# A change to a kernel

A Trainium2 kernel in raw Bass. Each change is traced through the code before it is run; then its result is given, and at the end why.

## The inputs

From the reference program:

~~~python
D_MODEL = 1024
BATCH = 1
SEQ = 256
DEPTH = 2
MEM_LEN = 256
HEAD_DIM = 64
LRU_WIDTH = 256
LRU_BLOCKS = 4
LRU_BLOCK = LRU_WIDTH // LRU_BLOCKS
CONV_WIDTH = 4
LRU_C = 8.0
FOX_HEADS = 8
FOX_WIDTH = FOX_HEADS * HEAD_DIM
RET_HEADS = 4
RET_WIDTH = RET_HEADS * HEAD_DIM
MIX_WIDTH = LRU_WIDTH + FOX_WIDTH + RET_WIDTH
SPLIT_SIZES = (LRU_WIDTH, LRU_WIDTH, FOX_WIDTH, FOX_WIDTH, FOX_WIDTH, FOX_HEADS, RET_WIDTH, RET_WIDTH, RET_WIDTH, RET_WIDTH)
IN_WIDTH = sum(SPLIT_SIZES)
CROSS_HEADS = 4
CROSS_HEAD_DIM = D_MODEL // CROSS_HEADS
D_FF = ((8 * D_MODEL + 3 * 256 - 1) // (3 * 256)) * 256
Q_BLOCK = 128
RET_CHUNK = 128
ROPE_THETA = 10000.0
EPS = 1e-6
DEPTH_2 = 1
D_MIX = D_MODEL
N_HEADS = 8
N_KV_HEADS = 2
D_ATTN = N_HEADS * HEAD_DIM
D_KV = N_KV_HEADS * HEAD_DIM
WINDOW = 128
BLOCK = 128
D_GMLP = D_MIX - D_ATTN
CHUNK = 128
N_GMLP_GROUPS = 8
GMLP_GROUP_DIM = D_GMLP // N_GMLP_GROUPS
D_IN = D_ATTN + 2 * D_KV + 2 * D_GMLP
N_EXPERTS = 16
CAPACITY_FACTOR = 2
def setup_inputs(seed=0):
    out = dict(first_inputs(seed))
    for name, value in second_inputs(seed + 1).items():
        if name != "x":
            out[name + "_2"] = value
    return out
def setup_inputs(seed=0):
    import zlib
    import numpy as np
    out = dict(_drawn_inputs(seed))
    spreads = {}
    factors = {'b_rg': 8.0,
     'b_ig': 8.0,
     'post_ffn_g': 3.208,
     'b_ada_2': 6.329,
     'norm_pre_mix_2': 3.564,
     'norm_post_mix_2': 4.075,
     'sink_2': 64.0,
     'sgu_ln_g_2': 21.609,
     'sgu_ln_b_2': 200.0,
     'b_s_2': 5.673,
     'norm_out_attn_2': 5.071,
     'norm_out_gmlp_2': 5.338,
     'norm_post_ffn_2': 4.462}
    for name, (base, spread) in spreads.items():
        noise = np.random.default_rng([zlib.crc32(name.encode()), seed]).standard_normal(out[name].shape)
        drawn = base * np.exp(spread * noise) if base else spread * noise
        out[name] = __import__('jax').numpy.asarray(drawn.astype(out[name].dtype))
    for name, factor in factors.items():
        out[name] = (out[name] * factor).astype(out[name].dtype)
    return out
~~~

## The kernel

This version passes the check below. Parts that the changes do not touch are left out, as marked.

~~~python
from contextlib import ExitStack
import math
import numpy as np
import concourse.bass as bass
from concourse import mybir
F32 = mybir.dt.float32
I32 = mybir.dt.int32
F32R = mybir.dt.float32r
ALU = mybir.AluOpType
ACT = mybir.ActivationFunctionType
AX = mybir.AxisListType
EPS = 1e-6
# ... lines 13 to 19 left out
    for _n, _k in (("pre_mix", 8), ("pre_cross", 8), ("pre_ffn", 8), ("conv_w", 8), ("conv_b", 2),
                   ("b_rg", 2), ("b_ig", 2), ("lam", 2)):
        _col(f"{_n}{_l}", _k)
# ... lines 23 to 28 stand in the diff
    c = np.zeros((128, NCONST), np.float32)
    p = np.arange(128)
    c[:, 0:128] = np.eye(128)
    c[:, C_MASK + 128:C_MASK + 256] = np.where(p[None, :] <= p[:, None], 0.0, NEG)
    gamma = np.log1p(-np.exp2(-5.0 - np.arange(4)))
    diff = p[None, :] - p[:, None]
    for h in range(4):
        own = np.where(diff >= 0, np.exp(gamma[h] * np.maximum(diff, 0)), 0.0) / 8
        c[:, C_DEC + 384 * h:C_DEC + 128 + 384 * h] = own
        c[:, C_DEC + 128 + 384 * h:C_DEC + 256 + 384 * h] = np.exp(gamma[h] * (diff + 128)) / 8
        c[:, C_DEC + 256 + 384 * h:C_DEC + 384 + 384 * h] = own
    for t in range(2):
        d = np.abs(128 * t + p[:, None] - np.arange(256)[None, :])
# ... lines 42 to 48 stand in the diff
class Signals:
    def __init__(self, nc, ctx):
        self.nc, self.ctx, self.sems, self.count, self.value, self.first = nc, ctx, {}, {}, {}, True
# ... lines 52 to 55 left out
    def up(self, family, *key, by=1):
        n = self.count[family] = self.count.get(family, 0) + by
        assert ((family, *key) not in self.value) if self.first else self.value[(family, *key)] == (family, n), (family, key)
        self.value[(family, *key)] = (family, n)
        return self.sem(family), by
    def step(self, family):
        self.count[family] = self.count.get(family, 0) + 1
        return self.sem(family), 1
# ... lines 64 to 67 left out
    def at(self, *name):
        family, n = self.value.get(name, (name[0], 1)) if self.first else self.value[name]
        return self.sem(family), n
# ... lines 71 to 75 left out
class Banks:
# ... lines 77 to 81 left out
    def take(self, name, hold):
        i = self.next % 4
        while i in self.held.values():
            i = (i + 1) % 4
        self.next = i + 1
        self.n[i] += 1
        self.uses[name] = (i, self.n[i])
        if hold:
            self.held[name] = i
        return i, self.n[i]
# ... lines 92 to 110 left out
class Beside:
# ... lines 112 to 115 left out
    def step(self, n=1):
        for _ in range(n):
            for jobs in self.lanes:
                if jobs:
                    try:
                        next(jobs[0])
                    except StopIteration:
                        jobs.pop(0)
# ... lines 124 to 133 stand in the diff
    return ap.rearrange("p a b -> p (a b)")
def two(ap):
    return ap.rearrange("p (a b) -> p a b", a=2)
def part(pair, *ix):
    return [x[ix] for x in pair]
def memory(nc, ctx):
    M = Memory()
    def sb(name, shape, dt=F32, at=ctx):
        return at.enter_context(nc.sbuf_tensor(name, shape, dt))
    M.PS = ctx.enter_context(nc.psum_tensor("PS", [128, 8, 512], F32))
# ... lines 144 to 150 stand in the diff
    J1 = C1[:, NCONST + 512:NCONST + 512 + 3584]
    M.ID = M.CST[:, 0:128]
    M.XN, M.GA = (N1[:, 2048 * i:2048 * i + 2048].rearrange("p (a b) -> p a b", a=2) for i in range(2))
    M.PP = [J1[:, 512 * i:512 + 512 * i] for i in range(3)]
    M.PQ = [J1[:, 1536 + 512 * i:2048 + 512 * i] for i in range(2)]
    M.JK = J1[:, 2560:3584]
    M.DG, M.D2, M.D3 = (M.JK[:, 256 * i:256 * i + 256] for i in range(1, 4))
    M.TEMP = [M.JK[:, 256 * i:256 * i + 256] for i in range(4)]
    M.SQ = M.JK[:, 256:768]
    M.PT = sb("PT", [128, PC["n"]])
    M.X = sb("X", [128, 2, 1024])
    M.WR = sb("WR", [128, 8, 16])
    M.T = sb("T", [128, 288])
    M.CSN = sb("CSN", [128, 4, 32])
    M.WF = sb("WF", [128, 8, 8])
    M.ONE = sb("ONE", [128, 8], F32R)
    M.FH, M.FL = (sb(n, [128, 64], F32R)[:, 0:64].rearrange("p (a b) -> p a b", a=8) for n in ("FH", "FL"))
    with ExitStack() as first:
        M.S = sb("S", [128, 10240], F32, first)
        M.BD = sb("BD", [128, 4, 128], F32, first)
        M.MEM = [sb(n, [128, 8, 256], F32R, first) for n in ("MEMh", "MEMl")]
        M.HT = [sb(n, [128, 8, 256], F32R, first) for n in ("HTh", "HTl")]
        M.W = sb("W", [128, 2048 * NW], F32, first)
        M.SLOT = [M.W[:, 2048 * i:2048 * i + 2048] for i in range(NW)]
        M.SLOT = M.SLOT[-1:] + M.SLOT[:-1]
        M.WH = [sb(f"WH{i}", [128, 2048], F32R, first) for i in (1, 0)][::-1]
# ... lines 177 to 183 stand in the diff
    M.WRG, M.FOLD, M.LC, M.LP = BD[:, 0:144], BD[:, 144:160], M.WF[:, :, :].rearrange("p a b -> p (a b)")[:, 0:16], M.DG
# ... lines 185 to 194 stand in the diff
        if len(shape) == 2:
# ... lines 196 to 202 stand in the diff
    M.LX = view(5120, 2, 259)
    M.RQ, M.RK, M.RV, M.RG = (view(6144 + 512 * i, 2, 256) for i in range(4))
    M.QR, M.KR, M.S1 = view(8192, 2, 256), view(8704, 2, 256), view(9216, 2, 256)
    M.R1, M.R2 = (v.rearrange("p (t h f) -> p t h f", t=2, h=4) for v in (M.DG, M.D2))
    M.ZF = [v[0:8, :] for v in (M.DG, M.D2, M.D3, M.JK[:, 0:256])]
    M.CN = M.MX[0][0:72, 6, :]
    M.ANG = M.S[:, 9728:9792].rearrange("p (t f) -> p t f", t=2)
# ... lines 210 to 215 stand in the diff
    M.AS = [M.AK[:, :, 32 * i:32 * i + 32] for i in range(4)]
    M.AW = [view(3072 + 2048 * i, 8, 256) for i in range(2)]
    M.K2, M.V2 = view(1024, 2, 256), view(1536, 2, 128)
    M.VG, M.UG = view(1792, 2, 512), view(2816, 2, 512)
    M.G1, M.G2 = view(3840, 2, 512), view(4864, 2, 512)
    M.WS, M.LN = view(5888, 8, 128), view(6912, 2, 512)
    M.AT, M.GM = view(7936, 2, 512), view(8960, 2, 512)
    M.HD = [view(4096 + 704 * i, 704) for i in range(2)]
    M.HH = [view(5504 + 704 * i, 22, 32) for i in range(2)]
    M.SG = [view(6912 + 256 * i, 256) for i in range(2)]
    M.R4 = view(7424, 2, 128)
    M.DN = [view(8192 + 1024 * i, 2, 512) for i in range(2)]
    M.small, at = {}, 0
    for name, n in (("mhalf", 1), ("warm", 1), ("zero", 1), ("ss4", 4), ("ms", 2), ("rs", 2), ("rs2", 2), ("spl", 4),
                    ("sp1", 4), ("sp2", 4), ("sp3", 4), ("sp4", 4), ("sp5", 4), ("hb", 8), ("cs", 8), ("MT", 32),
                    ("gs", 16), ("bf", 2), ("snk", 8), ("nmx", 16), ("mxx", 16), ("sms", 16), ("rcp", 16), ("esk", 16),
# ... lines 232 to 237 stand in the diff
    up, at, same, M = C.sig.up, C.sig.at, C.sig.same, C.M
    PS, HT, MX, MEM, X, S = M.PS, M.HT, M.MX, M.MEM, M.X, M.S
# ... lines 240 to 242 left out
    def take(name, hold=False):
        i, k = C.banks.take(name, hold)
        if k > 1:
            e.wait_ge(C.sig.sem(f"bank{i}"), k - 1)
        return PS[:, 4 + i, :]
    def free(*use):
        return C.free(use)
    def drop(name):
        C.banks.held.pop(name)
    def mm(o, l, r, start, stop):
        return e.matmul(o, l, r, start=start, stop=stop, skip_group_check=True)
# ... lines 254 to 263 left out
    def proj_t(name, l, n, src, to, off=0, norm=None):
        m, u = unit(name, l, "cols", n, off)
        ps = two(take(to, hold=True))
        for j in range(2):
            for k in range(8):
                if norm and j == 0:
                    e.wait_ge(*at("biased_low", k) if norm == ("mix2",) else at("lo", norm, k))
# ... lines 271 to 277 left out
    def proj_r(name, l, n, src, to, off=0):
        m, u = unit(name, l, "cols", n, off)
        ps = two(take(to, hold=True))
# ... lines 281 to 289 left out
    def y_unit(name, l, n, src, y, of=None, start=False, last=False):
# ... lines 291 to 324 left out
    def busy(name, n):
        use = ("busy", *name)
        ps = take(use)
        for _ in range(n):
            ins = mm(ps[:, 0:256], M.ID, M.CST[:, 0:256], True, True)
        ins.then_inc(*C.freed(*use))
# ... lines 331 to 371 left out
        ps, acc, ones = take(("ada", n)), products(i, M), M.CST[:, C_ONES:C_ONES + 128]
        if sec in (2, 5):
            ins = mm(ps[:, 0:256], ones, acc, True, True)
        elif sec in (3, 4):
# ... lines 376 to 634 left out
    def second():
# ... lines 636 to 665 left out
        def turned(h):
            P = M.PP[h % 3]
            e.wait_ge(*(at("pt_out", "second", h - 1) if h else at("yfree", "ffn", 1, 1, 0)))
            e.wait_ge(*at("exp", "second", h))
# ... lines 670 to 673 left out
            ins.then_inc(*up("pt", "second", h))
        def values(c):
            e.wait_ge(*(at("o2_out", 2 * c - 1) if c else at("yfree", "ffn", 1, 1, 1)))
            e.wait_ge(*at("pt_out", "second", 2 * c + 1))
# ... lines 678 to 684 left out
            ins.then_inc(*up("pv", "second", 2 * c + 1))
# ... lines 686 to 715 left out
        ps = take(("lc",))
        e.wait_ge(*at("wr"))
        e.wait_ge(*at("gs"))
# ... lines 719 to 742 left out
    def turn_x(t):
        e.wait_ge(*at("x", "mix2", t, 1))
# ... lines 745 to 750 left out
        ps = take(("lgp", t))
# ... lines 752 to 763 left out
    ps = take(("lg",))
    for t in range(2):
        e.wait_ge(*free("lgp", t))
        ins = mm(ps[:, 16 * t:16 * t + 16], M.LP[:, 128 * t:128 * t + 128], M.FOLD, True, True)
    ins.then_inc(*up("full", "lg"))
    aff = M.small["aff"]
    busy(("exp", 2), 3)
    ps = take(("aff_t",))
    e.wait_ge(*at("aff"))
# ... lines 773 to 794 stand in the diff
        i = place(C.loads)
        e.wait_ge(*at(f"b{i}", C.loads))
        C.loads += 1
        return M.BIG[i]
    def pair():
# ... lines 800 to 808 stand in the diff
        ins.then_inc(*up("chunk", C.loads - 1))
    def spare(name):
# ... lines 811 to 815 left out
    def turn_gates(ex):
        ps = spare(("sg", ex))
# ... lines 818 to 820 left out
        ins.then_inc(*up("full", "sg", ex))
    def scatter(ex, hf):
        e.wait_ge(*at(f"dn{hf}", ex))
        e.wait_ge(*free("sg", ex))
        for t in range(2):
            ps = spare(("scat", ex, hf, t))
            mm(ps, M.SG[ex % 2][:, 128 * t:128 * t + 128], M.DN[ex % 2][:, hf, :], True, True).then_inc(
                *up("full", "scat", ex, hf, t))
    def carry(ex, t):
        e.wait_ge(*at("hidden", ex, 1))
        for hf in range(2):
            e.wait_ge(*free("scat", ex - 1, hf, t))
            mm(PS[:, 2 * t + hf, :], M.ID, M.YA[:, t, 512 * hf:512 * hf + 512], True, False)
    def scatter_last(ex):
        e.wait_ge(*free("sg", ex))
        for t in range(2):
            for hf in range(2):
                if t == 0:
                    e.wait_ge(*at(f"dn{hf}", ex))
                mm(PS[:, 2 * t + hf, :], M.SG[ex % 2][:, 128 * t:128 * t + 128], M.DN[ex % 2][:, hf, :], False, True).then_inc(
# ... lines 841 to 855 left out
    def down(ex, i):
# ... lines 857 to 860 left out
        for hf in range(2):
# ... lines 862 to 873 left out
            elif i == 3:
                ins.then_inc(*up("down4", ex, 0))
        if i == 3:
            same(("down4", ex, 1), ("chunk", C.loads - 1))
# ... lines 878 to 895 stand in the diff
                        e.wait_ge(*at("hidden" if m else "gate", ex - 1, 1))
# ... lines 897 to 918 stand in the diff
                down(ex, i)
            for hf in range(2):
# ... lines 921 to 930 left out
def scalar_program(e, C):
    up, at, M, K = C.sig.up, C.sig.at, C.M, C.M.small
    PS, HT, MX, MEM, X = M.PS, M.HT, M.MX, M.MEM, M.X
    beside = Beside()
    step, now, free, freed = C.sig.step, C.sig.now, C.free, C.freed
# ... lines 936 to 941 left out
    def high(m):
# ... lines 943 to 945 left out
        e.activation(M.WH[m % 2][:, :], M.SLOT[m % NW], ACT.Copy).then_inc(*up("high", m))
# ... lines 947 to 962 left out
    def full(*use):
        e.wait_ge(*at("full", *use))
        i, _ = C.banks.uses[use]
        return PS[:, 4 + i, :]
# ... lines 967 to 972 left out
    def scaled(name, src=X, dst=M.XN1):
        for t in range(2):
            e.wait_ge(*at("rstd", name, t))
            e.activation(dst[:, t, 512:1024], src[:, t, 512:1024], ACT.Copy, scale=K["rs"][:, t:t + 1]).then_inc(
                *up("scaled_second", name, t))
    def turning(name, dst, first, chunks, gain):
        for k0 in range(0, chunks, 2):
            ps = two(full("turn", name, k0))
            for k in (k0, k0 + 1):
                g = 1.0 if gain is None else gain[:, k:k + 1]
                e.activation(dst[0][:, first + k, :], ps[:, k - k0, :], ACT.Identity, scale=g).then_inc(*up("hi", name, k))
# ... lines 984 to 991 left out
    def normed(name, gain):
        for k in range(8):
            e.wait_ge(*at("turned_in", *name, k % 4))
            if k >= 4:
                e.wait_ge(*at("lo", name, k - 4))
            e.activation(HT[0][:, k, :], two(PS[:, k % 4, :])[:, k // 4, :], ACT.Identity, scale=gain[:, k:k + 1]).then_inc(
# ... lines 998 to 1007 left out
    def post_squares(y, src=None):
        for t in range(2):
            for h in range(2):
# ... lines 1011 to 1014 left out
                e.activation(M.SQ, i, ACT.Square, scale=1.0 / 32, accum_out=K["ss4"][:, 2 * t + h:2 * t + h + 1]).then_inc(
                    *up("ysq", *y, t, h))
    def fill_out(l, kind, n):
        if kind == "k":
            e.activation(M.CK[:, 2 * n:2 * n + 2, :], two(full("k", l, n)), ACT.Copy).then_inc(*freed("k", l, n))
        else:
            e.activation(M.CV[:, :, 256 * n:256 * n + 256], two(full("v", l, n)), ACT.Copy).then_inc(*freed("v", l, n))
# ... lines 1022 to 1172 left out
        ps = two(full("rg", l))
        e.wait_ge(*at("rot", l, 0, 1))
        e.activation(M.S1, ps, ACT.Tanh, scale=0.5).then_inc(*up("rg_tanh", l))
# ... lines 1176 to 1257 left out
    e.activation(K["warm"], K["zero"], ACT.Square).then_inc(*step("act_step"))
# ... lines 1259 to 1276 left out
    def second():
# ... lines 1278 to 1280 left out
        for k0 in (0, 4):
            for k in (k0 + 2, k0 + 3):
                e.wait_ge(*at("turned_in", "mix2", k % 4))
                if k >= 4:
                    e.wait_ge(*at("biased_low", k - 4))
                e.activation(M.TEMP[k % 4], two(PS[:, k % 4, :])[:, k // 4, :], ACT.Identity, scale=K["gs"][:, k:k + 1],
                             bias=K["MT"][:, k:k + 1]).then_inc(*C.sig.step("act_step"))
            for k in range(k0, k0 + 4):
                e.wait_ge(*(now("act_step") if k % 4 > 1 else at("biased", k)))
                e.activation(HT[0][:, k, :], M.TEMP[k % 4], ACT.Copy).then_inc(*up("hi", ("mix2",), k))
        def q_out(n):
            e.activation(M.QT[:, 2 * n:2 * n + 2, :], two(full("q2", n)), ACT.Copy, scale=0.125).then_inc(*freed("q2", n))
        def scores(h):
            P = M.PP[h % 3]
            e.wait_ge(*at("nmx", "second", h))
# ... lines 1296 to 1298 left out
            e.activation(K["esk"][:, 2 * h:2 * h + 2], K["nmx"][:, 2 * h:2 * h + 2], ACT.Exp, bias=K["snk"][:, h:h + 1]).then_inc(
                *up("exp", "second", h))
        def turned(h):
            e.wait_ge(*at("pt", "second", h))
            if h >= 2:
                e.wait_ge(*at("pv", "second", h - 2))
            e.activation(M.PQ[h % 2], PS[:, 2, :], ACT.Copy).then_inc(*up("pt_out", "second", h))
            if h == 7:
                C.sig.same(("yfree", "heads2", 1, 0), ("pt_out", "second", h))
        def step(i, between=None, *args):
            if 2 <= i < 10:
                turned(i - 2)
            if between:
                between(*args)
            if i < 8:
                scores(i)
# ... lines 1315 to 1317 left out
        def gelu_square(name, n):
            y, t1, _ = gelu_views(name, n)
            e.activation(y, two(full(name + "g", n)), ACT.Copy).then_inc(*freed(name + "g", n))
# ... lines 1321 to 1324 left out
        def gelu_tanh(name, n):
            _, t1, t2 = gelu_views(name, n)
            e.wait_ge(*at("gelu_poly", name, n))
            e.activation(t2, t1, ACT.Tanh, scale=float(np.sqrt(2 / np.pi))).then_inc(*up("gelu_tanh", name, n))
# ... lines 1329 to 1331 left out
        ps = full("kv2")
        e.wait_ge(*at("k2"))
        e.activation(M.V2, two(ps[:, 256:512]), ACT.Copy).then_inc(*freed("kv2"))
# ... lines 1335 to 1347 left out
        def half_scaled(name, src, rs):
            e.wait_ge(*at("rstd", name, 0))
            e.activation(src[:, 0, :], src[:, 0, :], ACT.Copy, scale=rs[:, 0:1]).then_inc(*up("scaled_second", name, 0))
        e.wait_ge(*at("gated2", 0))
# ... lines 1352 to 1359 left out
        unit()
        unit()
# ... lines 1362 to 1401 stand in the diff
def vector_program(e, C):
    up, at, M, K = C.sig.up, C.sig.at, C.M, C.M.small
    PS, HT, MX, MEM, X = M.PS, M.HT, M.MX, M.MEM, M.X
    beside = Beside()
    now, free, freed, same = C.sig.now, C.free, C.freed, C.sig.same
# ... lines 1407 to 1412 left out
    def step():
        return C.sig.step("dve_step")
    def own():
        e.wait_ge(*now("dve_step"))
    def ts(o, i, s1, s2, o1, o2=None):
        return e.tensor_scalar(o, i, s1, None, o1) if o2 is None else e.tensor_scalar(o, i, s1, s2, o1, o2)
    def stt(o, a, s, b, o1, o2):
        return e.scalar_tensor_tensor(out=o, in0=a, scalar=s, in1=b, op0=o1, op1=o2)
    def low(m):
        i = m % 2
        e.wait_ge(*at("high", m))
        e.tensor_tensor(M.WL[i][:, :], M.SLOT[m % NW], M.WH[i][:, :].bitcast(F32),
                        ALU.subtract).then_inc(*up("low", m))
        done.add(m)
    def low_half(m, p):
        i, c = m % 2, slice(1024 * p, 1024 * p + 1024)
        e.wait_ge(*at("high", m))
        e.tensor_tensor(M.WL[i][:, c], M.SLOT[m % NW][:, c], M.WH[i][:, c].bitcast(F32),
                        ALU.subtract).then_inc(*(up("low", m) if p else up("low", m, "half")))
# ... lines 1432 to 1452 left out
    def full(*use):
        e.wait_ge(*at("full", *use))
        i, _ = C.banks.uses[use]
        return PS[:, 4 + i, :]
    def mean_square(name, ready, t, out):
        e.wait_ge(*ready)
        stt(K["ms"][:, t:t + 1], K["ss4"][:, 2 * t:2 * t + 1], EPS, K["ss4"][:, 2 * t + 1:2 * t + 2], ALU.add, ALU.add).then_inc(
            *up(out, *name, t))
    def norm_head(name, src=X, dst=M.XN1, together=False, between=None):
# ... lines 1462 to 1466 left out
        for t in range(2):
            if not together:
                mean_square((name,), at("sq", name, t, 1), t, "ms")
            e.wait_ge(*at("rstd", name, t))
            ts(dst[:, t, 0:512], src[:, t, 0:512], K["rs"][:, t:t + 1], None, ALU.mult).then_inc(*up("scaled_first", name, t))
    def normed(name, gain):
        for k in range(8):
            e.wait_ge(*at("hi", name, k))
            stt(HT[1][:, k, :], two(PS[:, k % 4, :])[:, k // 4, :], gain[:, k:k + 1], HT[0][:, k, :].bitcast(F32), ALU.mult, ALU.subtract).then_inc(
# ... lines 1476 to 1497 left out
    def post_norm(y, gain, src=None, tmp=M.TMP, between=None, before_sum=None):
        for t in range(2):
            if t and between:
                between()
            for h in range(2):
                if h:
                    mean_square(y, at("ysq", *y, t, 1), t, "pms")
                else:
                    e.wait_ge(*at("ysq", *y, t, 0))
                c = slice(512 * h, 512 * h + 512)
                i = PS[:, 2 * t + h, :] if src is None else src[:, t, c]
                g = gain[:, c]
                e.tensor_tensor(tmp[:, t, c], i, g, ALU.mult).then_inc(*up("yfree", *y, t, h))
            if t and before_sum:
                before_sum()
            e.wait_ge(*at("prs", *y, t))
            for h in range(2):
                c = slice(512 * h, 512 * h + 512)
                e.wait_ge(*at("yfree", *y, t, h))
                stt(X[:, t, c], tmp[:, t, c], K["rs2"][:, t:t + 1], X[:, t, c], ALU.mult, ALU.add).then_inc(*up("x", *y, t, h))
# ... lines 1518 to 1539 left out
        ps, sec, j = PS[:, 4 + i, :], n // 4, n % 4
# ... lines 1541 to 1550 left out
        stt(o, i, 1.0 if sec in (1, 4) else 0.0, b, ALU.add, ALU.add).then_inc(*freed("ada", n))
# ... lines 1552 to 1599 left out
        e.tensor_copy(K["amx"], K["posf"].bitcast(I32)).then_inc(*step())
# ... lines 1601 to 1667 left out
            e.tensor_tensor_scan(ZF[0], ZF[2], K["zero"][0:8, :].broadcast_to([8, 256]), 0.0, ALU.add, ALU.add).then_inc(*step())
# ... lines 1669 to 1723 left out
        ps = two(full("lx", l))
# ... lines 1725 to 1812 left out
        ps = two(full("rg", l))
# ... lines 1814 to 1911 left out
        ins = e.tensor_copy(M.ONE[64 * i:64 * i + 64, :], M.ID[0:64, 0:8])
# ... lines 1913 to 1929 left out
    def second():
        nonlocal here
        e.wait_ge(*free("ada", 23))
        e.tensor_tensor(K["gs"][:, 0:8], par("npm2", 0, 8), K["MT"][:, 8:16], ALU.mult)
        e.tensor_tensor(K["gs"][:, 8:16], par("npf2", 0, 8), K["MT"][:, 24:32], ALU.mult).then_inc(*up("gs"))
# ... lines 1935 to 1990 left out
        def gelu_out(name, n):
            y, _, t2 = gelu_views(name, n)
            e.wait_ge(*at("gelu_tanh", name, n))
            stt(y, t2, 1.0, y, ALU.add, ALU.mult).then_inc(*up("gelu", name, n))
# ... lines 1995 to 2004 left out
        def layer_norm():
            e.wait_ge(*at("ln_rs"))
            ts(K["rs"], K["rs"], 0.5, None, ALU.mult).then_inc(*step())
            own()
            for t in range(2):
                v = M.VG[:, t, :]
                ts(v, v, K["mv"][:, 2 * t:2 * t + 1], K["rs"][:, t:t + 1], ALU.subtract, ALU.mult).then_inc(*up("ln_c", t))
        unit()
        unit()
        e.wait_ge(*at("gb", "mix2"))
        e.tensor_tensor(M.GA[:, 0, :], M.GA[:, 0, :], M.GB, ALU.mult).then_inc(*up("ga_mix"))
        ps = full("kv2")
# ... lines 2017 to 2044 left out
        def spatial(t):
            ps = full("sgu", t)
            e.tensor_tensor(M.GM[:, t, :].rearrange("p (g c) -> p g c", g=8), ps.rearrange("p (g c) -> p g c", g=8),
                            par("b_s", 0, 8).unsqueeze(2).broadcast_to([128, 8, 64]), ALU.add).then_inc(*freed("sgu", t))
        def gated(t):
# ... lines 2050 to 2052 left out
            stt(o, o, 0.5, M.UG[:, t, :], ALU.mult, ALU.mult).then_inc(*up("gated2", t))
# ... lines 2054 to 2057 left out
        def half_scaled(name, src, rs):
            e.wait_ge(*at("rstd", name, 1))
            ts(src[:, 1, :], src[:, 1, :], rs[:, 1:2], None, ALU.mult).then_inc(*up("scaled_first", name, 1))
# ... lines 2061 to 2065 left out
        e.wait_ge(*at("gated2", 1))
# ... lines 2067 to 2074 left out
        ts(K["amx"][:, 0:1], K["ss4"][:, 1:2], 1.0 / 512, EPS, ALU.mult, ALU.add).then_inc(*up("ms", ("at",), 0))
        half_scaled(("at",), M.AT, K["rs"])
        e.tensor_copy(M.LC, full("lc")[:, 0:16]).then_inc(*freed("lc"))
        run_all(turning(("gm",), MX, 4, 4, par("nog2", 0, 4)))
        unit()
        run_all(turning(("at",), MX, 0, 4, par("noa2", 0, 4)))
# ... lines 2081 to 2086 stand in the diff
        unit()
        unit()
# ... lines 2089 to 2100 stand in the diff
            *freed("x_t", 1, a))
        if a == 0:
            mean_square((("exp",),), at("sq", ("exp",), 1, 1), 1, "ms")
    e.tensor_copy(M.LP[:, 128:256], full("lgp", 1)[:, 0:128]).then_inc(*freed("lgp", 1))
    lg, aff = full("lg"), K["aff"]
    for t in range(2):
        e.wait_ge(*at("rstd", ("exp",), t))
        c = slice(16 * t, 16 * t + 16)
        ins = stt(aff[:, c], lg[:, c], K["rs"][:, t:t + 1], M.LC, ALU.mult, ALU.add)
    ins.then_inc(*freed("lg"))
    e.wait_ge(*free("lg"))
# ... lines 2112 to 2118 stand in the diff
    for t in range(2):
# ... lines 2120 to 2127 stand in the diff
        e.max(m8, src).then_inc(*step())
        own()
        e.match_replace(wk, m8, src, -1.0).then_inc(*(step() if i else freed("aff_t")))
        if i:
            own()
        else:
# ... lines 2134 to 2157 stand in the diff
            o, g, u = M.HD[e2][:, 352 * hf:352 * hf + 352], PS[:, hf, 0:352], PS[:, 2 + hf, 0:352]
            e.wait_ge(*at("h_tanh", ex, hf))
            stt(o, o, 1.0, g, ALU.add, ALU.mult).then_inc(*up("gate", ex, hf))
            e.wait_ge(*at("gate", ex, hf))
            e.wait_ge(*at("gu", ex, 1))
            stt(o, o, 0.5, u, ALU.mult, ALU.mult).then_inc(*up("hidden", ex, hf))
        if ex >= 2:
# ... lines 2165 to 2170 stand in the diff
                e.tensor_copy(M.DN[e2][:, 1, :], PS[:, 5, :]).then_inc(*up("dn1", ex))
            for t in range(2 if ex < 15 else 0):
                o = M.YA[:, t, 512 * hf:512 * hf + 512]
                e.wait_ge(*at("full", "scat", ex, hf, t))
                i, _ = C.banks.uses[("scat", ex, hf, t)]
# ... lines 2176 to 2178 left out
                else:
                    e.wait_ge(*free("scat", ex - 1, hf, t))
# ... lines 2181 to 2183 left out
def gpsimd_program(e, C):
    up, at, M, K, D = C.sig.up, C.sig.at, C.M, C.M.small, C.D
    free = C.free
    def power(o, i, n):
        return e.tensor_tensor(o, i, K["mhalf"] if n == 1 else K["mhalf"].broadcast_to([128, n]), ALU.pow)
    def rstd(name, rs=K["rs"], ms=K["ms"]):
        for t in range(2):
            e.wait_ge(*at("ms", name, t))
            power(rs[:, t:t + 1], ms[:, t:t + 1], 1).then_inc(*up("rstd", name, t))
# ... lines 2193 to 2196 left out
    def gain(row, *to):
        e.dma_start(M.GB, row.broadcast_to([128, 1024])).then_inc(*up("gb", *to, by=16))
    e.memset(K["mhalf"], -0.5)
    e.memset(K["zero"], 0.0)
    e.memset(flat(M.BD[:, :, :]), 0.0).then_inc(*up("set"))
    e.wait_ge(*at("set"))
    for l in range(2):
        rstd(("mix", l))
        e.wait_ge(*at("lo", ("mix", l), 7))
        e.dma_start(M.WF[:, :, :], D["w_in"][l][:, 2048:2056].rearrange("(k p) n -> p k n", p=128)).then_inc(*up("wf", l, by=16))
        for g, wg in enumerate(("w_rg", "w_ig")):
            for c in range(2):
                for h in range(2):
                    key = (l,) if (g, c, h) == (1, 1, 1) else (l, g, c, h)
                    e.dma_start(M.BD[64 * h:64 * h + 64, 2 * g + c, 64 * h:64 * h + 64], D[wg][l, 2 * c + h]).then_inc(
                        *up("bd", *key, by=16))
        if l == 0:
            e.dma_start(M.WR[:, :, :], D["w_router_2"][0].rearrange("(p k) n -> p k n", k=8)).then_inc(*up("wr", by=16))
# ... lines 2215 to 2219 left out
        for n, (raw, res) in enumerate(((M.S1, M.RQ), (M.QR, M.RK))):
            x, o = (v.rearrange("p t (h s f) -> p t h s f", h=4, s=2) for v in (raw, res))
            e.wait_ge(*free("rk" if n else "rq", l))
            for s in range(2):
# ... lines 2224 to 2228 left out
                e.tensor_tensor(o[:, :, :, s], M.R1, M.R2, ALU.add if s else ALU.subtract).then_inc(*up("rot", l, n, s))
# ... lines 2230 to 2241 left out
        if l:
            e.wait_ge(*at("y", "cross", 1))
            for g in range(2):
                e.dma_start(M.GA[:, g, :], D["b_ada_2"][0:1, 2048 + 3072 * g:3072 + 3072 * g].broadcast_to([128, 1024])).then_inc(
# ... lines 2246 to 2251 left out
    e.dma_start(M.WS, D["w_st"]).then_inc(*up("ws", by=16))
    e.dma_start(M.LN[:, 0, :], D["sgu_ln_g_2"][0:1, :].broadcast_to([128, 512])).then_inc(*up("ln", 0, by=16))
    e.dma_start(M.LN[:, 1, :], D["sgu_ln_b_2"][0:1, :].broadcast_to([128, 512])).then_inc(*up("ln", by=16))
    e.wait_ge(*at("ln_ms"))
    power(K["rs"], K["ms"], 2).then_inc(*up("ln_rs"))
# ... lines 2257 to 2263 left out
    rstd(("gm",), K["rs2"])
    rstd(("at",), K["rs"], K["amx"])
    e.wait_ge(*at("full", "turn", ("gm",), 2))
# ... lines 2267 to 2283 stand in the diff
    up, at, same, M, K, D = C.sig.up, C.sig.at, C.sig.same, C.M, C.M.small, C.D
    units = C.units.all
    def load_unit(m):
# ... lines 2287 to 2293 left out
        e.dma_start(M.SLOT[m % NW].rearrange("p (a b) -> p a b", a=a),
                    src.rearrange("(k p) n -> p k n", p=128)).then_inc(*up(f"w{m % NW}", m, by=16))
# ... lines 2296 to 2300 left out
    for t in range(2):
        e.dma_start(M.X[:, t, :], D["x"][0, 128 * t:128 * t + 128, :]).then_inc(*up(f"x{t}", by=16))
        for h in range(2):
            same(("x", t, h), (f"x{t}",))
    e.dma_start(M.CST[:, 0:128], D["consts"][:, 0:128]).then_inc(*up("id", by=16))
    load_unit(0)
    e.dma_start(M.PT[:, :], D["params"]).then_inc(*up("par", by=16))
    e.dma_start(K["posf"].bitcast(I32), D["positions_t"]).then_inc(*up("sm", 0, by=16))
    e.dma_start(K["bf"][0:8, :], D["fox_b_t"]).then_inc(*up("sm", 1, by=16))
    e.dma_start(K["snk"], D["sink_2"].broadcast_to([128, 8])).then_inc(*up("sm", by=16))
# ... lines 2311 to 2313 left out
    e.dma_start(M.CST[:, 128:NCONST], D["consts"][:, 128:NCONST]).then_inc(*up("cst", by=16))
    for t in range(2):
        e.dma_start(M.XN[:, t, :], D["mem"][0, 128 * t:128 * t + 128, :]).then_inc(*up(f"mem{t}", by=16))
# ... lines 2317 to 2324 left out
    c, user = 0, {}
    def buffer():
        nonlocal c
# ... lines 2328 to 2333 stand in the diff
            lo, hi = M.PLACE[i]
            e.wait_ge(*at("full", "v", 1, 3))
            e.wait_ge(*at("full", "ug", 1))
            for m in range(n - NW, n):
                if 18944 + 2048 * ((m - 1) % NW) < hi and 18944 + 2048 * ((m - 1) % NW + 1) > lo:
                    e.wait_ge(*at("low", m))
            if hi > 29184:
                e.wait_ge(*at("y", "mix2"))
            elif hi > 27136:
                e.wait_ge(*at("unit", n - 2))
        user[i] = c
        c += 1
        return M.BIG[i], f"b{i}", c - 1
    for ex in range(16):
        for wname in ("w_gate_2", "w_up_2", "w_down_2"):
            w = D[wname][0, ex].rearrange("(p r) d -> p (r d)", p=128)
            for i in range(4):
                if c == EXTRA:
                    e.wait_ge(*at("full", "lg"))
                    e.wait_ge(*at("sq", ("exp",), 1, 1))
                    e.wait_ge(*at("ga_moe"))
# ... lines 2355 to 2369 stand in the diff
                if (ex, wname, i) == (15, "w_down_2", 3):
                    for j, piece in enumerate(PIECES):
                        lo, hi = 512 * piece[0], 512 * piece[-1] + 512
                        e.dma_start(buf[:, lo:hi], w[:, BIG * i + lo:BIG * i + hi]).then_inc(*up(f"piece{j}", 0, by=16))
                    continue
                e.dma_start(buf, w[:, BIG * i:BIG * i + BIG]).then_inc(*up(sem, key, by=16))
    for t in range(2):
        for h in range(2):
            e.wait_ge(*at("x", "moe", t, h))
            e.dma_start(out[0, 128 * t:128 * t + 128, 512 * h:512 * h + 512], M.X[:, t, 512 * h:512 * h + 512]).then_inc(
# ... lines 2380 to 2383 left out
        self.M, self.D, self.sig = M, D, sig
        self.banks, self.units = Banks(), Units()
    def free(self, *use):
        use = use[0] if len(use) == 1 and isinstance(use[0], tuple) else use
        i, k = self.banks.uses[use]
        return self.sig.sem(f"bank{i}"), k
    def freed(self, *use):
        i, _ = self.banks.uses[use]
        return self.sig.sem(f"bank{i}"), 1
def program(nc, D, out):
    with ExitStack() as ctx:
        C = Shared(memory(nc, ctx), D, Signals(nc, ctx))
# ... lines 2396 to 2401 left out
        C.sig.first, C.sig.count = False, {}
# ... lines 2403 to 2435 left out
        parts.append((eighths if s in (3, 4) else rows)(np.asarray(inputs["b_ada_2"])[0, 1024 * s:1024 * s + 1024]))
# ... lines 2437 to 2456 left out
~~~

## The check

Each version is built for the chip and then run in the instruction-level simulator with its race detector on. The run must end, and the outputs must be finite and agree with the reference within bounds. A version can fail by a data race, a semaphore race, a deadlock, NaN or inf, wrong values, a read of memory that it has not written, or a refusal by the build. The simulator fills memory that was never written with NaN and refuses most reads of bytes that still belong to an earlier tile.

## Change 1, to the kernel above

~~~diff
--- before.py
+++ after.py
@@ -23,6 +23,7 @@
 for _n, _k in (("mem", 8), ("npm2", 8), ("noa2", 4), ("nog2", 4), ("npf2", 8), ("b_ada", 48), ("b_s", 8),
                ("c", 8)):
     _col(_n, _k)
+PICKED = 1024.0
 C_ONES, C_FREQ, C_IOTA, C_MASK, C_DEC, C_DIST = 128, 256, 288, 320, 576, 2112
 NCONST = 2624
 def constants():
@@ -42,7 +43,7 @@
         c[:, C_DIST + 256 * t:C_DIST + 256 + 256 * t] = np.where(d <= 128, -d, -1e33)
     c[:, C_ONES:C_ONES + 128] = 1
     c[:, C_FREQ:C_FREQ + 32] = (10000.0 ** (-np.arange(32, dtype=np.float32) / np.float32(32))).astype(np.float32)
-    c[:, C_IOTA:C_IOTA + 32] = 1 + np.arange(32)
+    c[:, C_IOTA:C_IOTA + 32] = 1 + np.arange(32) - PICKED
     return c
 NW = 4
 BIG = 5632
@@ -124,10 +125,12 @@
     def finish(self, job):
         while any(job in jobs for jobs in self.lanes):
             self.step()
+GROUPS = ((0,), (1,), (2, 4, 6), (3, 5, 7))
 PIECES = ((0, 1, 2), (3, 4, 5, 6), (7, 8, 9), (10,))
-EXTRA = 6
+EXTRA = 7
+FIRST = (0, 6, 1, 2, 3, 4, 5)
 def place(c):
-    return c % 6 if c < EXTRA else (c - 1) % 6
+    return FIRST[c] if c < EXTRA else (c - EXTRA - 1) % 6
 class Memory:
     pass
 def flat(ap):
@@ -144,7 +147,7 @@
     with ExitStack() as dense:
         CN1 = sb("CN1", [128, NCONST + 512 + 3584 + 4096], F32, dense)
     sb("below", [128, NCONST + 4096 + 2048])
-    M.SEL = sb("SEL", [128, 2, 512], F32R)
+    M.SEL = sb("SEL", [128, 2, 512])
     sb("above", [128, 1024])
     C1, N1 = CN1[:, 0:NCONST + 4096], CN1[:, NCONST + 4096:NCONST + 8192]
     M.CST, M.AD = C1[:, 0:NCONST], [C1[:, NCONST + 256 * i:NCONST + 256 + 256 * i] for i in range(2)]
@@ -177,7 +180,7 @@
         M.WL = [sb(f"WL{i}", [128, 2048], F32R, first) for i in range(2)]
         M.MX = [sb(n, [128, 8, 256], F32R, first) for n in ("MXh", "MXl")]
     M.XS = sb("XS", [128, 8, 512])
-    M.XP = [sb(f"XP{i}", [128, 2, 1024], F32R) for i in range(2)]
+    sb("hidden", [128, 4096])
     HALF = sb("HALF", [128, BIG // 2])
     WB = sb("WB", [128, BIG * 5])
     BD = M.BD[:, :, :].rearrange("p a b -> p (a b)")
@@ -185,10 +188,12 @@
     M.HF = N1[:, 0:2048].rearrange("p (a b) -> p a b", a=8)
     M.YA = N1[:, 0:2048].rearrange("p (a b) -> p a b", a=2)
     M.W1 = N1[:, 2048:3072].rearrange("p (a b) -> p a b", a=4)
+    M.NID = M.CSN[0:16, 0, 0:16]
     M.PLACE = [(11008 + BIG * i, 11008 + BIG * i + BIG) for i in range(5)]
     M.PLACE.insert(1, None)
     M.BIG = [WB[:, BIG * i:BIG * i + BIG] for i in range(5)]
     M.BIG.insert(1, C1[:, 320:320 + BIG])
+    M.BIG.append(M.S[:, 0:BIG])
     M.HALVES = [CN1[:, 320 + BIG:320 + BIG + BIG // 2], HALF[:, :]]
     def view(a, *shape):
         v = M.S[:, a:a + math.prod(shape)]
@@ -196,7 +201,7 @@
             v = v.rearrange("p (a b) -> p a b", a=shape[0])
         return v
     M.GB = view(9216, 1024)
-    M.XN1, M.XE = view(7168, 2, 1024), view(2048, 2, 1024)
+    M.XN1 = view(7168, 2, 1024)
     M.QT, M.KT, M.V = view(0, 4, 256), view(1024, 4, 256), view(2048, 2, 512)
     M.XC, M.LY = view(3072, 2, 256), view(3584, 2, 256)
     M.A1, M.A2, M.A3, M.A4 = (view(4096 + 512 * i, 2, 256) for i in range(4))
@@ -210,6 +215,7 @@
     M.TURNS = M.S[:, 9792:9856].rearrange("p (t f) -> p t f", t=2)
     M.REST = M.S[:, 9856:9984].rearrange("p (s t f) -> p s t f", s=2, t=2)
     M.CQ, M.TMP = view(0, 8, 256), view(0, 2, 1024)
+    M.TMP2, M.XS0 = view(8192, 2, 1024), view(7680, 8, 32)
     M.CV, M.CK = M.XN, N1[:, 2048:4096].rearrange("p (a b) -> p a b", a=8)
     M.A = [view(512 * i, 2, 256) for i in range(2)]
     M.AK = view(2048, 8, 128)
@@ -232,6 +238,8 @@
                     ("st6", 12), ("mv", 4), ("s80", 8), ("s81", 8), ("s82", 8), ("s83", 8), ("s84", 8), ("posf", 2),
                     ("aff", 32), ("amx", 2), ("asm", 2)):
         M.small[name] = M.T[:, at:at + n]
+        if name == "nmx":
+            M.small["affs"] = M.T[:, at:at + 32]
         at += n
     return M
 def tensor_program(e, C):
@@ -773,22 +781,30 @@
     for t in range(2):
         ins = e.transpose(ps[0:16, 128 * t:128 * t + 128], aff[:, 16 * t:16 * t + 16], M.ID)
     ins.then_inc(*up("full", "aff_t"))
-    busy(("exp", 3), 12)
+    busy(("exp", 3), 11)
     ps = take(("pos_t",))
     e.wait_ge(*at("pos"))
     for t in range(2):
-        ins = e.transpose(ps[:, 16 * t:16 * t + 16], M.W1[0:16, 3, 128 * t:128 * t + 128], M.ID[0:16, 0:16])
+        for j, by in ((3, M.ID[0:16, 0:16]), (2, M.NID)):
+            ins = mm(ps[:, 16 * t:16 * t + 16], M.W1[0:16, j, 128 * t:128 * t + 128], by, j == 3, j == 2)
     ins.then_inc(*up("full", "pos_t"))
     busy(("exp", 4), 2)
-    def gather(k, name="xs", a=0, b=512):
-        ps = take((name, k))[:, a:b]
-        if name == "xs0" and k == 0:
+    def picked(ps, k, a, b):
+        for t in range(2):
+            ins = mm(ps, X[:, t, :].rearrange("p (q k) -> p k q", k=8)[:, k, :], M.SEL[:, t, a:b], t == 0, t == 1)
+        return ins
+    def gather_first(i):
+        ps = take(("xs0", i))
+        if i == 0:
+            e.wait_ge(*at("sel0"))
+        for k in GROUPS[i]:
+            ins = picked(ps[:, 32 * k:32 * k + 32], k, 0, 32)
+        ins.then_inc(*up("full", "xs0", i))
+    def gather(k):
+        ps = take(("xs", k))
+        if k == 0:
             e.wait_ge(*free("pos_t"))
-            e.wait_ge(*at("xp"))
-        for t in range(2):
-            for j in range(2):
-                ins = mm(ps, M.XP[j][:, t, :].rearrange("p (q k) -> p k q", k=8)[:, k, :], M.SEL[:, t, a:b], t == j == 0, t == j == 1)
-        ins.then_inc(*up("full", name, k))
+        picked(ps[:, 32:512], k, 32, 512).then_inc(*up("full", "xs", k))
     C.loads = 0
     rest = 0
     def chunk():
@@ -800,9 +816,6 @@
         if C.loads == EXTRA:
             C.loads += 1
             return M.HALVES
-        if C.loads == EXTRA + 1:
-            C.loads += 1
-            return M.BIG[0][:, 0:BIG // 2], M.BIG[0][:, BIG // 2:BIG]
         buf = chunk()
         return buf[:, 0:BIG // 2], buf[:, BIG // 2:BIG]
     def taken(ins):
@@ -878,18 +891,16 @@
     for ex in range(16):
         for m in range(2):
             if ex == m == 0:
-                gather(0, "xs0", 0, 32)
-                gather(1, "xs0", 0, 32)
+                for i in range(4):
+                    gather_first(i)
             for k in range(8):
                 if k % 2 == 0:
                     bufs = pair()
                 if C.loads - 1 == EXTRA:
                     e.wait_ge(*at(f"half{k % 2}"))
-                if C.loads - 1 == EXTRA + 1:
-                    e.wait_ge(*at(f"x{k % 2}", "half"))
                 if ex == m == 0:
-                    e.wait_ge(*free("xs" if k > 1 else "xs0", k))
-                if (ex, m) == (1, 0) and k < 2:
+                    e.wait_ge(*free("xs0", k if k < 2 else 2 + k % 2))
+                if (ex, m) == (1, 0):
                     e.wait_ge(*free("xs", k))
                 if k == 0:
                     if ex:
@@ -897,22 +908,17 @@
                     else:
                         e.wait_ge(*at("yfree", "mix2", m, 0))
                         e.wait_ge(*at("yfree", "mix2", m, 1))
-                lhs = M.XS[:, k, 32 * ex:32 * ex + 32]
+                lhs = M.XS[:, k, 32 * ex:32 * ex + 32] if ex else M.XS0[:, k, :]
                 for hf in range(2):
                     for q in range(4):
                         c0 = 704 * q + 352 * hf
                         ins = mm(PS[32 * q:32 * q + 32, 2 * m + hf, 0:352], lhs, bufs[k % 2][:, c0:c0 + 352], k == 0, k == 7)
                 if k % 2:
                     taken(ins)
-                    if ex == m == 0 and k < 7:
-                        gather(k + 1)
-                        gather(k + 2)
-                    if ex == m == 0 and k == 5:
-                        gather(0, "xs", 32, 512)
-                        gather(1, "xs", 32, 512)
-                elif ex == m == k == 0:
-                    ins.then_inc(*up("full", "half"))
             same(("gu", ex, m), ("chunk", C.loads - 1))
+        if ex == 0:
+            for k in range(8):
+                gather(k)
         turn_gates(ex)
         if ex < 15:
             for i in range(4):
@@ -1362,40 +1368,38 @@
         unit()
         post_squares(("mix2",))
     second()
-    def xp_high(t):
-        e.wait_ge(*at("rstd", ("exp",), t))
-        e.activation(M.XP[0][:, t, :], X[:, t, :], ACT.Copy, scale=K["rs"][:, t:t + 1]).then_inc(*up("xp_high", t))
     squares(("exp",), X, ("x", "mix2"), (0,))
     for a in range(2):
         e.activation(M.HF[:, 4 * a:4 * a + 4, 0:128], full("x_t", 0, a).rearrange("p (k s) -> p k s", k=4), ACT.Copy).then_inc(
             *freed("x_t", 0, a))
     squares(("exp",), X, ("x", "mix2"), (1,))
-    xp_high(0)
     e.activation(M.LP[:, 0:128], full("lgp", 0)[:, 0:128], ACT.Copy).then_inc(*freed("lgp", 0))
-    xp_high(1)
     e.wait_ge(*at("amx"))
     for t in range(2):
         o = K["aff"][:, 16 * t:16 * t + 16]
         ins = e.activation(o, o, ACT.Exp, bias=K["amx"][:, t:t + 1], accum_out=K["asm"][:, t:t + 1])
     ins.then_inc(*up("aexp"))
-    def xs_out(k, name="xs", a=0, b=512):
-        e.activation(M.XS[:, k, a:b], full(name, k)[:, a:b], ACT.Identity, scale=K["gs"][:, 8 + k:9 + k],
-                     bias=K["MT"][:, 16 + k:17 + k]).then_inc(*freed(name, k))
-    xs_out(0, "xs0", 0, 32)
-    for k in range(2, 8, 2):
-        xs_out(k)
-    xs_out(0, "xs", 32, 512)
+    def xs_out(k, o, i):
+        return e.activation(o, i, ACT.Identity, scale=K["gs"][:, 8 + k:9 + k], bias=K["MT"][:, 16 + k:17 + k])
+    for i in (0, 2):
+        ps = full("xs0", i)
+        for k in GROUPS[i]:
+            ins = xs_out(k, M.XS0[:, k, :], ps[:, 32 * k:32 * k + 32])
+        ins.then_inc(*freed("xs0", i))
     for ex in range(16):
-        ps = full("sg", ex)
-        if ex >= 2:
-            e.wait_ge(*at("full", "scat", ex - 2, 1, 1))
-        e.activation(M.SG[ex % 2], ps[:, 0:256], ACT.Copy).then_inc(*freed("sg", ex))
         if ex >= 2:
             e.wait_ge(*at("turned", ex - 2))
         e.wait_ge(*at("gu", ex, 0))
         for hf in range(2):
             e.activation(M.HD[ex % 2][:, 352 * hf:352 * hf + 352], PS[:, hf, 0:352], ACT.Tanh, scale=0.5).then_inc(
                 *up("h_tanh", ex, hf))
+        if ex == 0:
+            for k in range(0, 8, 2):
+                xs_out(k, M.XS[:, k, 32:512], full("xs", k)[:, 32:512]).then_inc(*freed("xs", k))
+        ps = full("sg", ex)
+        if ex >= 2:
+            e.wait_ge(*at("full", "scat", ex - 2, 1, 1))
+        e.activation(M.SG[ex % 2], ps[:, 0:256], ACT.Copy).then_inc(*freed("sg", ex))
         e.wait_ge(*at("down4", ex, 0))
         e.activation(M.DN[ex % 2][:, 0, :], PS[:, 4, :], ACT.Copy).then_inc(*up("dn0", ex))
     post_squares(("moe",))
@@ -2081,6 +2085,7 @@
         unit()
         e.wait_ge(*at("wr"))
         e.memset(M.WRG[:, 128:144], 0.0)
+        ts(M.NID, M.ID[0:16, 0:16], -PICKED, None, ALU.mult)
         e.tensor_reduce(M.FOLD, M.ID.rearrange("p (g e) -> p e g", g=4)[:, 0:16, :], AX.X, ALU.add)
         e.tensor_tensor(M.WRG[:, 0:128].rearrange("p (k e) -> p k e", k=8), M.WR[:, :, :],
                         K["gs"][:, 8:16].unsqueeze(2).broadcast_to([128, 8, 16]), ALU.mult).then_inc(*up("wrg"))
@@ -2089,12 +2094,8 @@
         e.wait_ge(*at("gb", "moe"))
         e.tensor_tensor(M.GA[:, 1, :], M.GA[:, 1, :], M.GB, ALU.mult).then_inc(*up("ga_moe"))
         e.wait_ge(*at("ga_mix"))
-        post_norm(("mix2",), M.GA[:, 0, :])
+        post_norm(("mix2",), M.GA[:, 0, :], tmp=M.TMP2)
     second()
-    def xp_low(t, h):
-        c = slice(512 * h, 512 * h + 512)
-        e.wait_ge(*at("xp_high", t))
-        return stt(M.XP[1][:, t, c], X[:, t, c], K["rs"][:, t:t + 1], M.XP[0][:, t, c].bitcast(F32), ALU.mult, ALU.subtract)
     mean_square((("exp",),), at("sq", ("exp",), 0, 1), 0, "ms")
     for a in range(2):
         e.tensor_copy(M.HF[:, 4 * a:4 * a + 4, 128:256], full("x_t", 1, a).rearrange("p (k s) -> p k s", k=4)).then_inc(
@@ -2112,7 +2113,6 @@
     e.tensor_reduce(K["amx"], aff.rearrange("p (t e) -> p t e", t=2), AX.X, ALU.max).then_inc(*step())
     own()
     ts(K["amx"], K["amx"], -1.0, None, ALU.mult).then_inc(*up("amx"))
-    xp_low(0, 0)
     e.wait_ge(*at("aexp"))
     e.reciprocal(K["asm"], K["asm"]).then_inc(*step())
     own()
@@ -2120,8 +2120,6 @@
         ins = ts(K["aff"][:, 16 * t:16 * t + 16], K["aff"][:, 16 * t:16 * t + 16], K["asm"][:, t:t + 1], None, ALU.mult)
     ins.then_inc(*up("aff"))
     wk, m8, msk, pos = M.W1[0:16, 0, :], M.W1[0:16, 1, 0:8], M.W1[0:16, 2, :], M.W1[0:16, 3, :]
-    xp_low(0, 1)
-    xp_low(1, 0)
     at_ = full("aff_t")[0:16, 0:256]
     for i in range(4):
         src = wk if i else at_
@@ -2134,24 +2132,30 @@
             e.wait_ge(*free("aff_t"))
     ts(msk, wk, 0.0, None, ALU.is_lt).then_inc(*step())
     own()
-    e.tensor_tensor_scan(pos, msk, K["zero"][0:16, :].broadcast_to([16, 256]), 0.0, ALU.add, ALU.add).then_inc(*step())
+    e.tensor_tensor_scan(pos, msk, K["zero"][0:16, :].broadcast_to([16, 256]), 0.0, ALU.add, ALU.add).then_inc(*up("pos"))
+    ps, iota = full("pos_t"), M.CST[:, C_IOTA:C_IOTA + 32]
+    for t in range(2):
+        ins = ts(M.SEL[:, t, 0:32], iota, ps[:, 16 * t:16 * t + 1], K["rs"][:, t:t + 1], ALU.is_equal, ALU.mult)
+    ins.then_inc(*up("sel0"))
+    for t in range(2):
+        sel = M.SEL[:, t, 32:512].rearrange("p (e c) -> p e c", e=15)
+        ins = e.tensor_tensor(sel, ps[:, 16 * t + 1:16 * t + 16].unsqueeze(2).broadcast_to([128, 15, 32]),
+                              iota.unsqueeze(1).broadcast_to([128, 15, 32]), ALU.is_equal)
+    ins.then_inc(*step())
+    e.reciprocal(K["amx"], K["rs"]).then_inc(*step())
     own()
-    e.tensor_tensor(pos, pos, msk, ALU.mult).then_inc(*up("pos"))
-    xp_low(1, 1).then_inc(*up("xp"))
-    ps = full("pos_t")
-    sel = [M.SEL[:, t, :].rearrange("p (e c) -> p e c", e=16) for t in range(2)]
     for t in range(2):
-        ins = e.tensor_tensor(sel[t], ps[:, 16 * t:16 * t + 16].unsqueeze(2).broadcast_to([128, 16, 32]),
-                              M.CST[:, C_IOTA:C_IOTA + 32].unsqueeze(1).broadcast_to([128, 16, 32]), ALU.is_equal)
+        ts(M.SEL[:, t, 32:512], M.SEL[:, t, 32:512], K["rs"][:, t:t + 1], None, ALU.mult)
+    for t in range(2):
+        ins = ts(K["affs"][:, 16 * t:16 * t + 16], aff[:, 16 * t:16 * t + 16], K["amx"][:, t:t + 1], None, ALU.mult)
     ins.then_inc(*freed("pos_t"))
-    e.wait_ge(*free("pos_t"))
-    def xs_out(k, name="xs", a=0, b=512):
-        ts(M.XS[:, k, a:b], full(name, k)[:, a:b], K["gs"][:, 8 + k:9 + k], K["MT"][:, 16 + k:17 + k], ALU.mult, ALU.add).then_inc(
-            *freed(name, k))
-    xs_out(1, "xs0", 0, 32)
-    for k in range(3, 8, 2):
-        xs_out(k)
-    xs_out(1, "xs", 32, 512)
+    def xs_out(k, o, i):
+        return ts(o, i, K["gs"][:, 8 + k:9 + k], K["MT"][:, 16 + k:17 + k], ALU.mult, ALU.add)
+    for i in (1, 3):
+        ps = full("xs0", i)
+        for k in GROUPS[i]:
+            ins = xs_out(k, M.XS0[:, k, :], ps[:, 32 * k:32 * k + 32])
+        ins.then_inc(*freed("xs0", i))
     for ex in range(16):
         e2 = ex % 2
         for hf in range(2):
@@ -2165,6 +2169,9 @@
             e.wait_ge(*at("hh_free", ex - 2))
         e.wait_ge(*at("hidden", ex, 1))
         e.transpose(M.HH[e2][:, :, :], M.HD[e2].rearrange("p (c u) -> p u c", u=22)).then_inc(*up("turned", ex))
+        if ex == 0:
+            for k in range(1, 8, 2):
+                xs_out(k, M.XS[:, k, 32:512], full("xs", k)[:, 32:512]).then_inc(*freed("xs", k))
         for hf in range(2):
             if hf:
                 e.wait_ge(*at("down4", ex, 1))
@@ -2267,17 +2274,15 @@
     gain(D["norm_post_ffn_2"][0:1, :], "moe")
     post_rstd(("mix2",))
     rstd(("exp",))
-    e.wait_ge(*at("aff"))
     e.wait_ge(*free("pos_t"))
-    e.wait_ge(*at("full", "xs", 1))
     for ex in range(16):
         if ex:
             e.wait_ge(*at("full", "sg", ex - 1))
         for t in range(2):
             c = 16 * t + ex
             ins = e.tensor_tensor(M.R4[:, t, :].rearrange("p (q c) -> p q c", q=4),
-                                  M.SEL[:, t, 32 * ex:32 * ex + 32].bitcast(F32).unsqueeze(1).broadcast_to([128, 4, 32]),
-                                  K["aff"][:, c:c + 1].unsqueeze(2).broadcast_to([128, 4, 32]), ALU.mult)
+                                  M.SEL[:, t, 32 * ex:32 * ex + 32].unsqueeze(1).broadcast_to([128, 4, 32]),
+                                  K["affs"][:, c:c + 1].unsqueeze(2).broadcast_to([128, 4, 32]), ALU.mult)
         ins.then_inc(*up("r4", ex))
     post_rstd(("moe",))
 def sync_program(e, C, out):
@@ -2328,6 +2333,9 @@
         i = place(c)
         if i in user:
             e.wait_ge(*at("chunk", user[i]))
+        elif i == 6:
+            e.wait_ge(*at("gated2", 1))
+            e.wait_ge(*at("pv", "second", 7))
         elif M.PLACE[i] is None:
             e.wait_ge(*at("o2_out", 7))
         else:
@@ -2355,15 +2363,6 @@
                     for h in range(2):
                         lo = BIG * i + BIG // 2 * h
                         e.dma_start(M.HALVES[h], w[:, lo:lo + BIG // 2]).then_inc(*up(f"half{h}", by=16))
-                    c += 1
-                    continue
-                if c == EXTRA + 1:
-                    lo = BIG * i
-                    e.wait_ge(*at("full", "half"))
-                    e.dma_start(M.BIG[0][:, 0:BIG // 2], w[:, lo:lo + BIG // 2]).then_inc(*up("x0", "half", by=16))
-                    e.wait_ge(*at("chunk", 0))
-                    e.dma_start(M.BIG[0][:, BIG // 2:BIG], w[:, lo + BIG // 2:lo + BIG]).then_inc(*up("x1", "half", by=16))
-                    user[0] = c
                     c += 1
                     continue
                 buf, sem, key = buffer()
~~~

### Trace

1. Hunks in order.
- `PICKED` is added and `C_IOTA` is lowered by 1024.
- `GROUPS` and `FIRST` are added, `EXTRA` goes 6→7, and `place` changes.
- SEL becomes F32. XP gives way to a `hidden` filler of the same 4096 words. New views are `NID` (in CSN), `BIG[6]`=S[0:5632], `TMP2`=S[8192:10240], `XS0`=S[7680:7936] and `affs` (over nmx and mxx).
- TensorE: pos_t becomes two matmuls per t, `gather_first` takes four banks, and `gather(k)` for all eight k moves after expert 0's gate/up.
- ScalarE: `xp_high` goes, xs_out(even) moves after expert 0's tanh, and the SG copy moves later.
- VectorE: NID is written, SEL is scaled by rs, affs is formed, and xs_out(odd) moves after the transpose of expert 0.
- GpSimd: the waits on aff and `full xs 1` go, and it reads affs. Sync: an i==6 branch is added and the split chunk is removed.

2. Selection values. `pos` is an inclusive count of `msk`. pos_t = pos·1 + msk·(−1024), so a picked token has rank−1024 (−1023..−992) and `iota` = 1+i−1024 matches it. An unpicked token has 0..32 and never matches. Each t starts with j=3 and adds j=2; t=1's start clears bits only after t=0's group has ended, which the Trainium skill's PSUM page allows because data is kept. Iota sits at C1[288:320], below BIG[1]'s 320. Closes.

3. NID. It has no increment of its own, but `wrg` and later `pos` on the same queue follow it, and TensorE waits `at("pos")`. Is CSN still being read by the rotary work on GpSimd? VectorE passed `at("ln_rs")`, which GpSimd raises after its layer loop. Closes.

4. Scaling. SEL[0:32] is compared and multiplied by rs in one op, with one pointer scalar in PSUM and one in SBUF, both fp32. SEL[32:512] is compared, `step()` raised, `own()` waited, then multiplied in place. amx = 1/rs is also before `own()`, and ScalarE's use of amx ended at `aexp`. affs = aff/rs, so SEL·affs gives the gate. The last `ts` raises `freed("pos_t")`; GpSimd and `gather(0)` wait for it. nmx+mxx is 16+16 = 32 words, and their attention readers are past. Closes.

5. Chunks. c=0..6 go to 0,6,1,2,3,4,5; c=7 to HALVES; c=8 to (8−8)%6=0, c=13 to 5, c=14 to 0. Chunk 7 serves m=1, k=6 and 7, and `half{k%2}` matches. c=8 waits chunk 0, c=9 waits chunk 2 (`user[1]`=2), c=13 waits chunk 6. `at("b0",8)` is 32. `gu` keys are chunks 3 and 7. Closes.

6. Memory under `first`. S starts at word 0: XS covers S[0:4096], hidden covers 4096..8192, HALF 8192..11008, WB from 11008 as PLACE says. BIG[6] is read at expert 0, m=0, k=2,3. XS and HD are written by ScalarE only after `at("gu",0,0)`, which is chunk 3. VectorE's writes to XS follow `hidden`, and its writes to HD follow `h_tanh`. TMP2 overlies AT, GM and GB: the transposes precede y, and `post_norm` writes over GB only at t=1, after its wait on `prs` of t=0, which GpSimd raises after `pms`, a VectorE increment later than `ga_moe`. HALF's DMA waits `sq exp 1 1`, after the last TMP2 read. XS0 lies between R4's end 7680 and AT. Closes.

7. BIG[6]'s load waits `gated2 1` and `pv second 7`. QT, K2 and V2 end with pv; UG and VG end with gated2. Whether omitted lines 2067-2074 or 1352-1359 touch S[0:5632] afterwards is not visible; no printed line before the expert loop does.

8. gather_first. If pos_t holds bank b, busy takes b+1, then xs0 0..3 take b+2, b+3, b, b+1. xs0 2 waits pos_t's release, which needs nothing from TensorE beyond pos_t. Groups (2,4,6) and (3,5,7) match `2 + k % 2`. Each 32-column group is finished before the next start in its bank. Closes.

9. The late gathers. gather(4) waits xs 0's release (ScalarE, after `h_tanh` of expert 0); gather(5) waits xs 1's (VectorE, after the transpose of expert 0). Those need gu(0,0) and gu(0,1) and also gather(0) and gather(1), all already issued. No cycle. XS data for expert 1 is guarded by `e.wait_ge(*free("xs", k))` for every k.

10. What follows gather(7)? Eight takes rotate over banks 4..7, so each bank's last user is one of xs 4..7. Then `turn_gates(0)` takes one spare bank, and `down(0, i)` runs before expert 1's waits. Its results are read as `PS[:, 4, :]` (dn0) and `PS[:, 5, :]` (dn1), so down writes banks 4 and 5, two of those four. Does anything make it wait for their readers?

11. Formerly the answer was `turned`: ScalarE's xs_out came before `h_tanh`, VectorE's before `hidden`, and the transpose raised `turned` after both. Down reads HH, which needs `turned`. Now VectorE runs `.then_inc(*up("turned", ex))` first and only then `xs_out(k, M.XS[:, k, 32:512], ...)`; ScalarE raises `h_tanh` first and then does its even xs_out. So `turned` no longer implies any xs release.

12. Other orders tested. gather(7)'s own take covers only xs 3's release. The sg take covers only its own bank. The wait for chunk 8's data comes from a DMA gated on chunk 0, long past. `at("dn0")` and `at("dn1")` of expert 0 come after down. The full list of `free("xs", k)` stands at (1,0), after down(0). Lines 857-860 and 862-873 of `down` are left out; a release wait there would close this, but none is printed and none is added.

13. Consequence. Banks 4 and 5 are adjacent, so one holds an even k (read by ScalarE) and the other an odd k (VectorE). Down's first matmul into each overwrites xs columns 32..511 that may not have been copied. The Trainium skill's PSUM page says TensorE writing a bank while ScalarE or VectorE reads it is a collision that hardware does not arbitrate.

14. ScalarE order for later experts: SG after h_tanh. h_tanh needs gu(ex,0), sg needs r4, and R4 needs `full sg ex-1`; no cycle. SG's overwrite still waits `full scat ex-2`.

15. Weighing. Selection, chunk order, overlays and releases close, with step 7's omitted uses minor. The one open place is expert 0's down projection into banks 4 and 5, whose former protection through `turned` was removed by moving xs_out. On the printed lines nothing orders it, so a data race in PSUM is the likeliest first failure; a guard in the omitted part of `down` is the way it would pass.

Verdict before the run: it fails with a data race (chance of passing: 46 in 100).

### Result

The version passed the check. It also gave the right result on a Trainium2 chip.

## Why change 1 passed

A near version failed with a data race:

~~~text
RaceCondition: Single-core race (core 0)
READ(BD) without proper synchronization with prior op WRITE(HALF) that updates s_half1 to 16, but this READ only waited on s_half1 >= 0. The prior op is SDMA packets on HWDGE queue of SP (qSPDynamicHW) engines 0,1,2,3,4,5,6,7,8,9,10,11,12,13,14,15 (#183 on engine 0).
Prior Instruction I-15301 :  SP DMACopy out=[dt.float32@HALF_set:[[2816, 128], [1, 2816]]] in=[dt.float32@in_w_up_2_set+19712:[[22528, 128], [1, 2816]]] queue=qSPDynamicHW mode=Copy oob_is_err=True cce_op=AluOpType.bypass single_packet=False ant_dge_precooked=True  update:S[s_half1]+=16
[cut]
~~~

From that version to this one:

~~~diff
--- before.py
+++ after.py
@@ -189,5 +189,5 @@
     M.YA = N1[:, 0:2048].rearrange("p (a b) -> p a b", a=2)
     M.W1 = N1[:, 2048:3072].rearrange("p (a b) -> p a b", a=4)
-    M.NID = BD[0:16, 160:176]
+    M.NID = M.CSN[0:16, 0, 0:16]
     M.PLACE = [(11008 + BIG * i, 11008 + BIG * i + BIG) for i in range(5)]
     M.PLACE.insert(1, None)
~~~

The riskiest new operand is `M.NID`, the −1024 diagonal. It is written early, by `ts(M.NID, M.ID[0:16, 0:16], -PICKED, None, ALU.mult)`, and read late, by the `pos_t` matmuls. Its bytes must survive from one to the other.

In the near version it was `BD[0:16, 160:176]`. `M.BD` follows the 10240 words of `M.S` under `first`, so the operand lay at words 10400 to 10415. The later layout puts `HALF` at 8192 to 11008, over it. The blamed DMA, source offset 19712 = 5632·3 + 2816, is the second half of chunk 7 (expert 0, `w_up_2`, i = 3). Its issue waits `full lg`, `sq exp 1 1` and `ga_moe`. `WRG` and `FOLD`, also in BD, are last read for `lg`, so `full lg` covers them. The `pos_t` read comes after `lg`, so no printed wait orders it against the DMA: hence READ(BD) against WRITE(HALF) with `s_half1 >= 0`. The message does not name the reader; the `pos_t` matmul is likely.

`M.NID = M.CSN[0:16, 0, 0:16]` prevents this. CSN is allocated in `ctx`, outside `first`, and no later tensor covers it. The deciding rule, that nothing may overwrite an operand before its last read, is from the message and the code's addresses. The near version on the chip: not run.

The trace in hindsight. Steps 13 and 15 went wrong, resting on steps 10 to 12: step 13 took the unguarded overwrite as a consequence, and step 15 made "On the printed lines nothing orders it" the ground for a likely race. The absence of a release wait was assumed for the whole of `down`, though step 12 had said that some of its lines were not printed. The printed code shows only that `turned` stopped implying the xs releases; that does not show that `down` writes banks 4 and 5 unguarded. The run reported no race there, so an order exists, but which line gives it is not shown. Both steps should have ended as undecided.

Step 3 checked that TensorE's wait follows the write and that CSN's rotary reads were over. It did not ask whether the bytes stay intact until `pos_t`. Step 6 had already placed HALF at 8192 to 11008, and comparing that range with `M.NID`, and the HALF DMA's waits with `pos_t`, would have closed the question by CSN standing outside `first`. The passing version has neither fault.

To carry over. When a change parks a small constant in a reused buffer, compare its address range with every later overlay and check that the overlay's DMA waits for the constant's last read, not only for the buffer's older readers. A missing order cannot be claimed from a function printed only in part.
